# A change to a kernel

A Trainium2 kernel in raw Bass. Each change is traced through the code before it is run; then its result is given, and at the end why.

## The inputs

From the reference program:

~~~python
D_MODEL = 1024
BATCH = 1
SEQ = 128
DEPTH = 2
DEC_BATCH = 1
DEC_SEQ = 512
PAST_LEN = 128
GRID_W = 64
EPS = 1e-6
Q_BLOCK = 128
DA_H = 4
DA_HD = 64
DA_W = DA_H * 2 * DA_HD
ROPE_BASE = 10000.0
SSM_H = 8
SSM_P = 64
SSM_G = 2
SSM_HG = SSM_H // SSM_G
SSM_N = 128
SSM_DI = SSM_H * SSM_P
SSM_CHUNK = 128
CONV_W = 5
CONV_CH = SSM_DI + 2 * SSM_G * SSM_N
NA_H = 8
NA_HD = 64
NA_W = NA_H * NA_HD
WIN_R = 8
WIN_C = 16
QB_C = 16
IN_SIZES = (DA_W, DA_W, DA_W, SSM_DI, CONV_CH, 2 * SSM_H, NA_W, NA_W, NA_W)
IN_W = 3 * DA_W + SSM_DI + CONV_CH + 2 * SSM_H + 3 * NA_W
N_EXPERTS = 32
TOP_K = 4
EXPERT_FF = 128
SHARED_FF = 256
ROUTE_SCALE = 2.5
kernel_name = "hybrid_diffusion_trunk_step"
~~~

The reference program's inputs, by name, type and shape:

~~~text
x_prompt: float32 [1, 128, 1024]
x_sample: float32 [1, 512, 1024]
c: float32 [1, 1024]
cache_da_k: float32 [1, 2, 4, 128, 2, 64]
cache_da_v: float32 [1, 2, 4, 128, 128]
cache_na_k: float32 [1, 2, 8, 128, 64]
cache_na_v: float32 [1, 2, 8, 128, 64]
state_ssm_f: float32 [1, 2, 8, 64, 128]
state_ssm_b: float32 [1, 2, 8, 64, 128]
c_ctx: float32 [1024]
w_ada: float32 [2, 1024, 6144]
b_ada: float32 [2, 6144]
g_pre1: float32 [2, 1024]
g_post1: float32 [2, 1024]
g_pre2: float32 [2, 1024]
g_post2: float32 [2, 1024]
w_in: float32 [2, 1024, 4624]
w_gate: float32 [2, 1024, 3072]
da_lambda: float32 [2, 4, 64]
da_subln: float32 [2, 128]
ssm_conv_w: float32 [2, 5, 1024]
ssm_conv_b: float32 [2, 1024]
ssm_dt_bias: float32 [2, 2, 8]
ssm_a_log: float32 [2, 2, 8]
ssm_d: float32 [2, 8]
ssm_norm: float32 [2, 512]
na_rpb: float32 [2, 8, 15, 31]
w_br_da: float32 [2, 512, 1024]
w_br_ssm: float32 [2, 512, 1024]
w_br_na: float32 [2, 512, 1024]
w_out: float32 [2, 1024, 1024]
w_router: float32 [2, 1024, 32]
b_router: float32 [2, 32]
w_e_gate: float32 [2, 32, 1024, 128]
w_e_up: float32 [2, 32, 1024, 128]
w_e_down: float32 [2, 32, 128, 1024]
w_s_gate: float32 [2, 1024, 256]
w_s_up: float32 [2, 1024, 256]
w_s_down: float32 [2, 256, 1024]
~~~

## The kernel

This version passes the check below. Parts that the changes do not touch are left out, as marked.

~~~python
import math
from contextlib import ExitStack
import concourse.bass as bass
import numpy as np
from concourse import mybir
F32 = mybir.dt.float32
ALU = mybir.AluOpType
ACT = mybir.ActivationFunctionType
AX = mybir.AxisListType
P = 128
D = 1024
KT = D // P
DEPTH = 2
CTX = 128
LAT = 512
TOK = CTX + LAT
TILES = TOK // P
PAST = 128
# ... lines 19 to 21 left out
DA_H, DA_HD = 4, 64
NA_H, NA_HD = 8, 64
# ... lines 24 to 26 left out
WIN_R, WIN_C, QB_C = 8, 16, 16
NBLK = GRID_W // QB_C
# ... lines 29 to 32 left out
RPB_ROW = RPB_FRONT + RPB_R * WCOLS + 32
NE, TOP_K, FF, SFF = 32, 4, 128, 256
ROUTE_SCALE = 2.5
SEC = 512
# ... lines 37 to 63 left out
MOD_OF = {0: 0, 1: 1, 3: 2, 4: 3}
# ... lines 65 to 72 left out
def shape_constants():
# ... lines 74 to 91 left out
    rope = np.concatenate([np.cos(ang), np.sin(ang)], axis=1).astype(np.float32)
# ... lines 93 to 99 left out
    lam = np.zeros((DEPTH, P, 2), np.float32)
# ... lines 101 to 108 left out
        self.sem, self.n = sem, 0
# ... lines 110 to 127 left out
def load_section(cx, sp, L, i, first=False):
# ... lines 129 to 135 left out
    def fm(src, a, b, dst):
        sp.dma_start(dst, src[bass.ds(L, 1), :, a:b].rearrange("l (p k) n -> p (l k) n", k=KT)).then_inc(
# ... lines 138 to 145 left out
    elif kind == "br":
        src = w[{"a": "w_br_da", "s": "w_br_ssm", "n": "w_br_na"}[which]]
        sp.dma_start(slot.rearrange("p (k n) -> p k n", k=4),
                     src[bass.ds(L, 1)].rearrange("l (k p) n -> p (l k) n", p=P)).then_inc(lay.ring_full[s], 16)
# ... lines 150 to 162 left out
def project_fm(cx, pe, wide, c, lat, ctx, hT=None, kt_n=KT):
# ... lines 164 to 173 left out
class AdaJob:
    def __init__(self, cx, name, L, which, banks, fold_bank, slot, tmp, row):
        self.cx, self.L, self.which, self.banks, self.fold_bank = cx, L, which, banks, fold_bank
# ... lines 177 to 187 left out
    def load(self, eng, i):
        if i < len(self.which):
            a = self.which[i] * SEC
            eng.dma_start(self.slot[:, :].rearrange("p (k n) -> p k n", k=KT),
                          self.cx.w["w_ada"][self.L, :, a:a + SEC].rearrange("(p k) n -> p k n", k=KT)).then_inc(
# ... lines 193 to 216 left out
    def take(self, act, i):
# ... lines 218 to 227 left out
        if not self.is_gate(i):
            act.wait_ge(self.out, i + 1)
            section, half = self.which[i] // 2, self.which[i] % 2
            to = self.cx.mod_parts[self.L, MOD_OF[section]].rearrange("(j g) d -> g j d", g=2)
            for g in range(2):
                act.dma_start(to[g, :, half * SEC:(half + 1) * SEC], self.tmp[g:P:32, i % 2, :]).then_inc(
                    self.stored[i % 2], 16)
    def take_fold(self, act, i):
# ... lines 236 to 244 left out
        act.dma_start(self.cx.gate_rows[self.L, section // 3, :, half * SEC:(half + 1) * SEC], self.row).then_inc(
# ... lines 246 to 273 left out
        self.bias = tile[:, 128:144].rearrange("p (i k) -> p i k", i=2)
# ... lines 275 to 286 left out
    step = cx.vlink
# ... lines 288 to 297 left out
def load_gate(cx, sp, L, sub, gate, bias, gain, done):
# ... lines 299 to 302 left out
    sp.dma_start(bias, w["b_ada"][L:L + 1, section * D:(section + 1) * D].broadcast_to([P, D])).then_inc(done, 16)
    sp.dma_start(gain, w[("g_post1", "g_post2")[sub]][L:L + 1].broadcast_to([P, D])).then_inc(done, 16)
def finish_gate(cx, dve, gate, bias, gain):
    step = cx.vlink
# ... lines 307 to 312 left out
def stage_first(nc, cx):
    w = cx.w
    L = 0
    with ExitStack() as st:
        def sb(name, shape):
            return st.enter_context(nc.sbuf_tensor(name, shape, F32))
# ... lines 319 to 324 left out
        sem = cx.sem
        ps = cx.ps
# ... lines 327 to 371 left out
        def _(act):
# ... lines 373 to 377 left out
            for t in range(TILES):
                act.activation(xn[:, t, :], x[:, t, :], ACT.Square, accum_out=ms[:, 0, t:t + 1]).then_inc(
                    sem("squares_ready"), 1)
            act.wait_ge(sem("squares_ready"), TILES)
            act.activation(ms[:, 1, :], ms[:, 0, :], ACT.Sqrt, scale=1.0 / D, bias=cx.eps[:, :]).then_inc(
# ... lines 383 to 387 left out
            for k in range(KT):
                act.wait_ge(sem("xnT_ready"), k + 1)
                act.activation(cx.hT[:, k, CTX:TOK], ps[:, k % 4, :], ACT.Identity, scale=cx.mod_scale[:, 0, k, 1:2],
                               bias=cx.mod_shift[:, 0, k, 1:2]).then_inc(sem("h_lat_ready"), 1)
# ... lines 392 to 417 left out
def stage_ssm(nc, cx, L):
    w = cx.w
    sem = cx.sem
    LE, GT, GE, LT, ONES = cx.le, cx.gt, cx.ge, cx.lt, cx.ones
    with ExitStack() as st:
        def sb(name, shape):
            return st.enter_context(nc.sbuf_tensor(f"{name}_{L}", shape, F32))
# ... lines 425 to 451 left out
        ps = cx.ps
# ... lines 453 to 501 left out
        def _(pe):
# ... lines 503 to 569 left out
            pe.transpose(ps[:, 7, 0:52], rows[0:52, :], cx.ident[0:52, 0:52]).then_inc(sem("cols_turned"), 1)
# ... lines 571 to 618 left out
            pe.transpose(ps[0:2 * TILES * SSM_H, 3, 0:P], own[:, :], cx.ident).then_inc(sem("sums_turned"), 1)
# ... lines 620 to 674 left out
            for m in range(4):
# ... lines 676 to 678 left out
                for t in range(TILES):
                    out = ps[:, 2 + m % 2, 0:P] if t == 0 else ps[:, m % 2, tok(t - 1)]
                    ins = pe.transpose(out, xs[:, t, m * P:(m + 1) * P], cx.ident)
                ins.then_inc(sem("ossm_turned"), 1)
        @block.scalar
        def _(act):
# ... lines 685 to 724 left out
            act.activation(dv[:, 2], dv[:, 1], ACT.Exp, scale=-1.0)
            act.activation(hb[:, 1, :], hb[:, 1, :], ACT.Exp).then_inc(sem("dt_exp"), 1)
# ... lines 727 to 756 left out
            act.activation(dec[:, :, :, :].rearrange("p n t h -> p (n t h)"), ps[:, 6, 0:240], ACT.Exp).then_inc(
# ... lines 758 to 778 left out
            def squares(t):
# ... lines 780 to 782 left out
                for g in range(SSM_G):
                    act.activation(xdd[:, t % 2, g * 256:(g + 1) * 256], xs[:, t, g * 256:(g + 1) * 256],
                                   ACT.Square, accum_out=st2[:, 0, 2 * t + g:2 * t + g + 1]).then_inc(
                        sem("y_squares"), 1)
            for t in range(TILES):
                for d in range(2):
# ... lines 789 to 792 left out
                    for h in range(SSM_H):
                        c = (d * TILES + t) * SSM_H + h
                        ins = act.activation(mt[:, n % 3, h, :], sums[:, n % 2, h, :], ACT.Relu, scale=-1.0,
                                             bias=own[:, c:c + 1])
# ... lines 797 to 801 left out
                    act.activation(falls, falls, ACT.Exp, scale=-1.0).then_inc(sem("seg_exp"), 1)
                    if t and d == 0:
                        gate_lat(2 + t)
                    elif t:
# ... lines 806 to 810 left out
            act.activation(st2[:, 1, :], st2[:, 0, :], ACT.Sqrt, scale=1.0 / 256, bias=cx.eps[:, :]).then_inc(
# ... lines 812 to 845 left out
        def _(dve):
# ... lines 847 to 886 left out
            step(dve, dve.reciprocal(dv[:, 6], dv[:, 5]))
# ... lines 888 to 952 left out
            step(dve, dve.reciprocal(st2[:, 2, :], st2[:, 1, :]))
# ... lines 954 to 962 left out
def stage_mix_s(nc, cx, L):
    sem = cx.sem
    ps = cx.ps
    with ExitStack() as st:
# ... lines 967 to 971 left out
        def _(pe):
            wide = section_ready(cx, pe, ("br", "s")).rearrange("p (k n) -> p k n", k=4)
            for m in range(KT):
# ... lines 975 to 977 left out
                project_fm(cx, pe, wide, slice(m * P, (m + 1) * P), ps[:, b, :], ps[:, b + 1, 0:P], cx.oT, 4).then_inc(
# ... lines 979 to 982 left out
        def _(dve):
            for m in range(KT):
                b = 2 * (m % 4)
                to = cx.mixT[:, m, :]
                dve.wait_ge(sem("mix_s_mm"), m + 1)
                dve.scalar_tensor_tensor(out=to[:, CTX:TOK], in0=to[:, CTX:TOK], scalar=1.0, in1=ps[:, b, :],
                                         op0=ALU.add, op1=ALU.mult)
                dve.scalar_tensor_tensor(out=to[:, 0:CTX], in0=to[:, 0:CTX], scalar=1.0, in1=ps[:, b + 1, 0:P],
# ... lines 991 to 993 left out
def stage_mix(nc, cx, L, n, branch, g0):
    sem = cx.sem
    ps = cx.ps
# ... lines 997 to 999 left out
    first, second = slice(0, HALF), slice(HALF, TOK)
    with ExitStack() as st:
        def sb(name, shape):
            return st.enter_context(nc.sbuf_tensor(f"{name}{n}_{L}", shape, F32))
# ... lines 1004 to 1016 left out
        def weights(eng, q):
            wide = section_ready(cx, eng, ("gate", g0 + q // 2)).rearrange("p (k n) -> p k n", k=KT)
            a = slice((q % 2) * 2 * P, (q % 2) * 2 * P + P)
            b = slice((q % 2) * 2 * P + P, (q % 2) * 2 * P + 2 * P)
# ... lines 1021 to 1147 left out
def stage_da(nc, cx, L):
    w = cx.w
    sem = cx.sem
    ps = cx.ps
    KW = TOK + PAST
    units = [(t, h) for t in range(1, TILES) for h in range(DA_H)]
    with ExitStack() as st:
        def sb(name, shape):
            return st.enter_context(nc.sbuf_tensor(f"{name}_{L}", shape, F32))
        qT = sb("da_qT", [P, DA_H, TOK])
# ... lines 1158 to 1180 stand in the diff
                         cx.late[:, 0:2, 0:SEC], cx.late[0:2, 2, 0:SEC])
        else:
            ada = NoJob()
        block = st.enter_context(nc.Block())
        @block.sync
        def _(sp):
            sp.dma_start(stage[:, :, :], w["cache_da_k"].rearrange("o l h n t d -> (o l) h n (t d)")[
                bass.ds(L, 1)].rearrange("o h n d -> n (o h) d")).then_inc(sem("da_cache_k"), 16)
            sp.dma_start(v[:, 1, :].rearrange("p (h d) -> p h d", h=DA_H),
                         w["cache_da_v"].rearrange("o l h n d -> (o l) h n d")[bass.ds(L, 1)].rearrange(
                             "o h n d -> n (o h) d")).then_inc(sem("da_cache_v"), 16)
            sp.dma_start(rope[:, :, :].rearrange("p a b -> p (a b)"), w["k_rope"]).then_inc(sem("da_small"), 16)
            sp.dma_start(sub[:, :], w["da_subln"][bass.ds(L, 1)].broadcast_to([P, P])).then_inc(sem("da_small"), 16)
            sp.dma_start(lam[:, :, :].rearrange("p a b -> p (a b)"),
                         w["da_lambda"].rearrange("l a b -> l (a b)")[bass.ds(L, 1)].broadcast_to(
                             [P, 4 * DA_HD])).then_inc(sem("da_small"), 16)
# ... lines 1197 to 1200 left out
            sp.dma_start(cx.new_da_k.rearrange("o l h n t d -> (o l) h n (t d)")[bass.ds(L, 1)].rearrange(
                "o h n d -> n (o h) d"), stage[:, :, :]).then_inc(sem("da_stored"), 16)
            sp.wait_ge(sem("da_v_out"), 1)
            sp.dma_start(cx.new_da_v.rearrange("o l h n d -> (o l) h n d")[bass.ds(L, 1)].rearrange(
                "o h n d -> n (o h) d"), v[:, 0, :].rearrange("p (h d) -> p h d", h=DA_H)).then_inc(
                sem("da_stored"), 16)
            sp.wait_ge(sem("da_stored"), 32)
# ... lines 1208 to 1215 stand in the diff
                q, m = n < 4, n % 4
                wide = section_ready(cx, pe, ("in", "dq" if q else "dk")).rearrange("p (k n) -> p k n", k=KT)
                if n >= 2:
                    pe.wait_ge(sem("da_lat_out"), n - 1)
                    pe.wait_ge(sem("da_ctx_out"), n - 1)
                c = slice(m * P, (m + 1) * P)
                project_fm(cx, pe, wide, c, ps[:, n % 2, :], ps[:, 2 + n % 2, 0:P]).then_inc(sem("da_mm"), 1)
# ... lines 1223 to 1225 left out
                if n >= 2:
                    src = (qT if n - 2 < 4 else kT)[:, (n - 2) % 4, -LAT:]
                    if n >= 4:
                        pe.wait_ge(sem("da_sin"), n - 3)
                    pe.matmul(ps[:, 4 + n % 2, :], cx.rot, src, start=True, stop=True).then_inc(sem("da_rot"), 1)
# ... lines 1231 to 1233 left out
            def turn_caches():
# ... lines 1235 to 1237 left out
                for h in range(DA_H):
                    ins = pe.transpose(ps[:, 2, h * P:(h + 1) * P], stage[:, h, :], cx.ident)
                ins.then_inc(sem("da_kc_turned"), 1)
                for h in range(DA_H):
                    ins = pe.transpose(ps[:, 3, h * P:(h + 1) * P], kT[:, h, 0:CTX], cx.ident)
                ins.then_inc(sem("da_kc_turned"), 1)
            def ctx_scores():
                for h in range(DA_H):
                    for m in range(2):
                        part = slice(64 * m, 64 * m + 64)
                        ins = pe.matmul(ps[:, m, h * P:(h + 1) * P], qT[part, h, 0:CTX], kT[part, h, 0:CTX], start=True,
                                        stop=True)
                        if h == DA_H - 1:
                            ins.then_inc(sem("da_c_scores"), 1)
            def ctx_turn():
                pe.wait_ge(sem("da_c_ready"), 1)
                pe.wait_ge(sem("da_kc_out"), 1)
                for h in range(DA_H):
                    ins = pe.transpose(ps[:, 2, h * P:(h + 1) * P], ce[:, 0, h, :], cx.ident)
                ins.then_inc(sem("da_c_turned"), 1)
            def ctx_values():
# ... lines 1259 to 1261 left out
                for h in range(DA_H):
# ... lines 1263 to 1267 left out
            for t in range(TILES):
# ... lines 1269 to 1276 left out
                if t < 2:
# ... lines 1278 to 1280 left out
                    pe.matmul(ps[:, 4 + n % 2, :], cx.rot, kT[:, n - 6, -LAT:], start=True, stop=True).then_inc(
# ... lines 1282 to 1287 left out
                if t == 3:
                    ctx_values()
            pe.wait_ge(sem("da_v_mm"), TILES)
            pe.sem_inc(cx.ring_free, 1)
            pe.wait_ge(sem("da_c_exp"), 2 * DA_H)
            pe.wait_ge(sem("da_kc_out"), 1)
            pe.wait_ge(sem("da_roped"), 8)
# ... lines 1295 to 1319 stand in the diff
                for c in range(5):
                    ins = pe.matmul(ps[:, 7, 256:384], aT[:, c, :], v[:, c + 1, h * P:(h + 1) * P], start=(c == 0),
                                    stop=(c == 4))
# ... lines 1323 to 1331 stand in the diff
            values(len(units) - 1)
            def turn_out(h, t):
                out = ps[:, 4 + h // 2, (h % 2) * P:(h % 2 + 1) * P] if t == 0 else ps[:, h, tok(t - 1)]
                return pe.transpose(out, o[:, t, h * P:(h + 1) * P], cx.ident)
            pe.wait_ge(sem("da_exp"), 2 * len(units))
            pe.wait_ge(sem("da_normed"), 1)
            for h in range(DA_H):
# ... lines 1339 to 1341 left out
            for h in range(DA_H):
                turn_out(h, TILES - 1).then_inc(sem("oda_turned"), 1)
        @block.scalar
        def _(act):
            ada.load(act, 0)
            for n in range(8):
                act.wait_ge(sem("da_mm"), n + 1)
                dst = qT if n < 4 else kT
                act.activation(dst[:, n % 4, -LAT:], ps[:, n % 2, :], ACT.Copy,
                               scale=DA_HD ** -0.5 if n < 4 else 1.0).then_inc(sem("da_lat_out"), 1)
# ... lines 1352 to 1357 left out
            act.activation(ls[:, 2:4], ls[:, 0:2], ACT.Exp).then_inc(sem("da_lam_exp"), 1)
# ... lines 1359 to 1364 left out
            act.activation(kT[:, :, CTX:CTX + PAST], ps[:, 2, :].rearrange("p (h n) -> p h n", h=DA_H),
                           ACT.Copy).then_inc(sem("da_kc_out"), 1)
            for m in range(2):
                act.wait_ge(sem("da_c_max"), m + 1)
                for h in range(DA_H):
                    act.activation(ce[:, m, h, :], ps[:, m, h * P:(h + 1) * P], ACT.Exp, bias=cnm[:, m, h:h + 1],
                                   accum_out=csm[:, m, h:h + 1]).then_inc(sem("da_c_exp"), 1)
# ... lines 1372 to 1377 left out
            def evacuate(u):
                act.wait_ge(sem("da_turned"), u + 1)
                if u:
                    act.wait_ge(sem("da_o_mm"), u)
                else:
                    act.wait_ge(sem("da_c_mm"), 1)
                act.activation(aT[:, 1:5, :].rearrange("p c q -> p (c q)"), ps[:, 6, :], ACT.Copy)
# ... lines 1385 to 1400 stand in the diff
                    act.wait_ge(sem("da_squares"), t * DA_H)
                else:
                    act.wait_ge(sem("da_c_taken"), 1)
                    act.wait_ge(sem("da_roped"), 8)
                for h in range(DA_H):
                    act.activation(rt[:, 0, h * P:(h + 1) * P], o[:, t, h * P:(h + 1) * P], ACT.Square,
                                   accum_out=ss[:, 0, t * DA_H + h:t * DA_H + h + 1]).then_inc(sem("da_squares"), 1)
            def root(a, b):
# ... lines 1409 to 1423 stand in the diff
                if u % DA_H == 1 and u > DA_H:
                    squares(u // DA_H)
            squares(TILES - 1)
            root(TILES - 1, TILES)
            for h in range(DA_H):
                act.wait_ge(sem("oda_turned"), h + 1)
                act.activation(cx.oT[:, h, CTX:TOK], ps[:, h, :], ACT.Copy).then_inc(sem("oda_lat"), 1)
        @block.vector
        def _(dve):
            step = cx.vlink
            def rope_chunk(n):
                x = (qT if n < 4 else kT)[:, n % 4, -LAT:]
                dve.wait_ge(sem("da_rot"), n + 1)
                r = rt[:, n % 2, :]
                dve.tensor_tensor(r, ps[:, 4 + n % 2, :], rope[:, 1, :], ALU.mult).then_inc(sem("da_sin"), 1)
                step(dve, dve.tensor_tensor(x, x, rope[:, 0, :], ALU.mult))
                dve.tensor_tensor(x, x, r, ALU.add).then_inc(sem("da_roped"), 1)
            dve.wait_ge(sem("da_small"), 64)
            step(dve, dve.tensor_tensor(lam[:, 0:4:2, :], lam[:, 0:4:2, :], lam[:, 1:4:2, :], ALU.mult))
            dve.tensor_reduce(ls[:, 0:2], lam[:, 0:4:2, :], AX.X, ALU.add).then_inc(sem("da_lam_sums"), 1)
            for n in range(8):
                dve.wait_ge(sem("da_mm"), n + 1)
                dve.tensor_scalar((qT if n < 4 else kT)[:, n % 4, 0:CTX], ps[:, 2 + n % 2, 0:P],
                                  DA_HD ** -0.5 if n < 4 else 1.0, None, ALU.mult).then_inc(sem("da_ctx_out"), 1)
# ... lines 1448 to 1450 left out
            for m in range(2):
                dve.wait_ge(sem("da_c_scores"), m + 1)
                dve.tensor_reduce(cnm[:, m, :], ps[:, m, :].rearrange("p (h k) -> p h k", h=DA_H), AX.X, ALU.max,
                                  negate=True).then_inc(sem("da_c_max"), 1)
            dve.wait_ge(sem("da_lam_exp"), 1)
            step(dve, dve.tensor_tensor(ls[:, 4:5], ls[:, 3:4], ls[:, 2:3], ALU.subtract))
            step(dve, dve.tensor_tensor(ls[:, 5:6], ls[:, 4:5], lk[:, 0:1], ALU.subtract))
# ... lines 1458 to 1462 left out
            dve.wait_ge(sem("da_c_exp"), 2 * DA_H)
            step(dve, dve.reciprocal(crc, csm))
            step(dve, dve.tensor_tensor(cco, csm[:, 0, :], crc[:, 1, :], ALU.mult))
            step(dve, dve.tensor_scalar(cco, cco, ls[:, 5:6], None, ALU.mult))
            for h in range(DA_H):
                ins = dve.scalar_tensor_tensor(out=ce[:, 0, h, :], in0=ce[:, 1, h, :], scalar=cco[:, h:h + 1],
                                               in1=ce[:, 0, h, :], op0=ALU.mult, op1=ALU.add)
            ins.then_inc(sem("da_c_ready"), 1)
            dve.wait_ge(sem("da_c_mm"), 1)
            dve.tensor_tensor(o[:, 0, :].rearrange("p (h d) -> p h d", h=DA_H),
                              ps[:, 3, :].rearrange("p (h d) -> p h d", h=DA_H), spread(crc[:, 0, :], 2, P),
                              ALU.mult).then_inc(sem("da_c_taken"), 1)
# ... lines 1475 to 1494 stand in the diff
                dve.tensor_scalar(o[:, t, h * P:(h + 1) * P], ps[:, 7, 256:384], rc[:, u % 2, 0:1], None,
                                  ALU.mult).then_inc(sem("da_o_out"), 1)
            def norm(tiles, n):
                cols = slice(DA_H * tiles[0], DA_H * (tiles[-1] + 1))
                dve.wait_ge(sem("da_rms"), n)
                step(dve, dve.reciprocal(ss[:, 2, cols], ss[:, 1, cols]))
                for t in tiles:
                    for h in range(DA_H):
                        x = o[:, t, h * P:(h + 1) * P]
                        ins = dve.scalar_tensor_tensor(out=x, in0=x, scalar=ss[:, 2, t * 4 + h:t * 4 + h + 1],
                                                       in1=sub[:, :], op0=ALU.mult, op1=ALU.mult)
# ... lines 1506 to 1516 stand in the diff
            take(len(units) - 1)
            norm(range(TILES - 1, TILES), 2)
            for h in range(DA_H):
                dve.wait_ge(sem("oda_turned"), h + 1)
                dve.tensor_copy(cx.oT[:, h, 0:CTX], ps[:, 4 + h // 2, (h % 2) * P:(h % 2 + 1) * P]).then_inc(sem("oda_ctx"), 1)
def stage_na(nc, cx, L):
    w = cx.w
    sem = cx.sem
    ps = cx.ps
    KW = TOK + PAST
    ALLK = NKEY + PAST
    units = [(b, h) for b in range(1, 1 + NBLK) for h in range(NA_H)]
    NPAIR = NA_H // 2
    with ExitStack() as st:
        def sb(name, shape):
            return st.enter_context(nc.sbuf_tensor(f"{name}_{L}", shape, F32))
        qT = sb("na_qT", [P, 4, TOK])
        kT = sb("na_kT", [P, 4, KW])
# ... lines 1535 to 1539 left out
        bias = sb("na_bias", [P, 2, ALLK])
# ... lines 1541 to 1550 left out
        nmx = sb("na_nmx", [P, 4])
        sm = sb("na_sm", [P, 2, NA_H])
        rc = sb("na_rc", [P, 2, NA_H])
        if L + 1 < DEPTH:
            ada = AdaJob(cx, "ada_n", L + 1, (8, 9, 10, 11), (4,), 5, sb("na_ada_w", [P, KT * SEC]),
                         cx.late[:, 0:2, 0:SEC], cx.late[0:2, 2, 0:SEC])
# ... lines 1557 to 1563 left out
        def load_raw(eng, n):
            b, h = units[n]
            at = h * RPB_ROW + RPB_FRONT + col0(b - 1) - QB_C * (b - 1)
            src = bass.AP(tensor=cx.rpb_scratch.tensor, offset=L * (NA_H * RPB_ROW) + at,
                          ap=[[WCOLS, ROWS], [1, QB_C], [1, NKEY]])
            eng.dma_start(raw[:, n % 4, :], src).then_inc(sem(f"na_raw{n % 4}"), 16)
# ... lines 1570 to 1604 left out
        def _(pe):
# ... lines 1606 to 1614 left out
            for c in range(4):
                ins = pe.transpose(ps[:, 7, c * P:(c + 1) * P],
                                   stage[:, 2 * c:2 * c + 2, :].rearrange("p h d -> p (h d)"), cx.ident)
# ... lines 1618 to 1634 left out
            def ctx_scores(c):
# ... lines 1636 to 1641 left out
                for x in range(2):
                    part = slice(64 * x, 64 * x + 64)
                    pe.matmul(ps[:, 6 + x, 0:P], qT[part, c, 0:CTX], kT[part, c, 0:CTX], start=True, stop=True).then_inc(
                        sem("na_c_scores"), 1)
            def ctx_turn(c):
                pe.wait_ge(sem("na_c_exp"), 2 * c + 2)
                for x in range(2):
                    ins = pe.transpose(ps[:, 6, (1 + x) * P:(2 + x) * P], cpr[:, x, :], cx.ident)
# ... lines 1650 to 1657 left out
            def scores(g):
                b, h = units[2 * g]
                if g >= 2:
                    pe.wait_ge(sem("na_s_read"), 2 * g - 2)
                else:
                    pe.wait_ge(sem("na_lat_out"), 7 + g)
                    pe.wait_ge(sem("na_ctx_out"), 7 + g)
                c = h // 2
                q = [qT[64 * x:64 * x + 64, c, tok(b)] for x in range(2)]
                k = [kT[64 * x:64 * x + 64, c, :] for x in range(2)]
                out = [ps[:, s_bank(2 * g + x), :] for x in range(2)]
                j = b - 1
                for x in range(2):
                    pe.matmul(out[x][:, 0:NKEY], q[x],
                              grid(k[x][:, CTX + PAST:KW])[:, :, col0(j):col0(j) + WCOLS], start=True, stop=True)
                for x in range(2):
                    pe.matmul(out[x][:, NKEY:ALLK], q[x], k[x][:, CTX:CTX + PAST], start=True,
                              stop=True).then_inc(sem("na_scores"), 1)
            for n in range(8):
# ... lines 1677 to 1681 left out
                if n == 7:
                    scores(0)
# ... lines 1684 to 1696 left out
            def turn_new_keys():
                for c in range(4):
                    ins = pe.transpose(ps[:, 4, c * P:(c + 1) * P], kT[:, c, 0:CTX], cx.ident)
                ins.then_inc(sem("na_kc_turned"), 1)
            def turn(u):
# ... lines 1702 to 1704 left out
                elif u == 0:
                    pe.wait_ge(sem("na_k_staged"), 1)
                for c in range(3):
                    ins = pe.transpose(ps[:, 4 + u % 2, c * P:(c + 1) * P], pr[:, u % 2, c * P:(c + 1) * P], cx.ident)
                ins.then_inc(sem("na_turned"), 1)
            def values(u):
                b, h = units[u]
# ... lines 1712 to 1715 left out
                c = slice(h * 64, (h + 1) * 64)
# ... lines 1717 to 1721 left out
            def output(b):
# ... lines 1723 to 1727 left out
                src = o[:, b % 2, :] if b else oc
                for c in range(4):
                    ins = pe.transpose(ps[:, 7, c * P:(c + 1) * P], src[:, c * P:(c + 1) * P], cx.ident)
# ... lines 1731 to 1735 left out
            for u in range(len(units)):
                if u % 2 == 0 and u + 2 < len(units):
                    scores(u // 2 + 1)
# ... lines 1739 to 1747 left out
            values(len(units) - 1)
            output(NBLK)
        @block.scalar
        def _(act):
            ada.load(act, 0)
            for t in range(TILES):
                act.wait_ge(sem("na_v_mm"), t + 1)
                dst = v0[:, 0, :] if t == 0 else vlo[:, t - 1, :]
                act.activation(dst, ps[:, 6 + t % 2, :], ACT.Copy).then_inc(sem("na_v_out"), 1)
            act.wait_ge(sem("na_kc_turned"), 1)
            act.activation(kT[:, :, CTX:CTX + PAST], ps[:, 7, :].rearrange("p (h n) -> p h n", h=4),
                           ACT.Copy).then_inc(sem("na_kc_out"), 1)
            def ctx_exps(c):
                for x in range(2):
# ... lines 1762 to 1765 left out
                    act.activation(cpr[:, x, :], ps[:, 6 + x, 0:P], ACT.Exp, bias=cnm[:, h:h + 1],
                                   accum_out=csm[:, h:h + 1]).then_inc(sem("na_c_exp"), 1)
# ... lines 1768 to 1773 left out
            for n in range(8):
# ... lines 1775 to 1783 left out
                else:
                    act.activation(kT[:, c, -LAT:], ps[:, 1, :], ACT.Copy).then_inc(sem("na_lat_out"), 1)
# ... lines 1786 to 1795 left out
            for u, (b, h) in enumerate(units):
# ... lines 1797 to 1801 left out
                act.activation(pr[:, u % 2, :], pr[:, u % 2, :], ACT.Exp, bias=nmx[:, u % 4:u % 4 + 1],
                               accum_out=sm[:, b % 2, h:h + 1]).then_inc(sem("na_exp"), 1)
# ... lines 1804 to 1810 left out
            evacuate(len(units) - 1)
        @block.vector
        def _(dve):
            step = cx.vlink
            for x in range(2):
                ins = dve.memset(bias[:, x, NKEY:ALLK], 0.0)
            step(dve, ins)
            def ctx_maxima(c):
                for x in range(2):
                    h = 2 * c + x
                    dve.wait_ge(sem("na_c_scores"), 2 * c + x + 1)
                    dve.tensor_reduce(cnm[:, h:h + 1], ps[:, 6 + x, 0:P], AX.X, ALU.max, negate=True).then_inc(
                        sem("na_c_max"), 1)
            def ctx_take(c):
                pair = slice(2 * c, 2 * c + 2)
                dve.wait_ge(sem("na_c_mm"), c + 1)
                dve.wait_ge(sem("na_c_exp"), 2 * c + 2)
                step(dve, dve.reciprocal(crc[:, pair], csm[:, pair]))
# ... lines 1829 to 1833 left out
            def maxima(u):
                b, h = units[u]
                dve.wait_ge(sem("na_scores"), u + 1)
                if u >= 4:
                    dve.wait_ge(sem("na_exp"), u - 3)
                n = u
                dve.wait_ge(sem(f"na_raw{n % 4}"), 16 * (n // 4 + 1))
                dve.tensor_tensor(bias[:, u % 2, 0:NKEY], raw[:, n % 4, :], mask[:, b - 1, :], ALU.add).then_inc(
                    sem("na_bias_ready"), 1)
                dve.wait_ge(sem("na_bias_ready"), n + 1)
                if u >= 2:
                    dve.wait_ge(sem("na_turned"), u - 1)
                dve.tensor_tensor_reduce(out=pr[:, u % 2, :], in0=ps[:, s_bank(u), 0:ALLK], in1=bias[:, u % 2, :],
                                         scale=1.0, scalar=-3.0e38, op0=ALU.add, op1=ALU.max,
                                         accum_out=mx[:, u % 4:u % 4 + 1]).then_inc(sem("na_s_read"), 1)
                dve.wait_ge(sem("na_s_read"), n + 1)
                dve.tensor_scalar(nmx[:, u % 4:u % 4 + 1], mx[:, u % 4:u % 4 + 1], -1.0, None, ALU.mult).then_inc(
                    sem("na_max"), 1)
            for n in range(8):
                if n >= 2 and n % 2 == 0:
                    ctx_maxima(n // 2 - 1)
                if n == 7:
                    dve.wait_ge(sem("na_mask"), 16)
                    maxima(0)
                dve.wait_ge(sem("na_ctx_mm"), n + 1)
                dve.tensor_scalar((qT, kT)[n % 2][:, n // 2, 0:CTX], ps[:, 2 + n % 2, 0:P],
# ... lines 1860 to 1866 left out
            def take(b):
                step(dve, dve.reciprocal(rc[:, b % 2, :], sm[:, b % 2, :]))
# ... lines 1869 to 1872 left out
                dve.tensor_tensor(o[:, b % 2, :].rearrange("p (h d) -> p h d", h=NA_H),
                                  ps[:, 6, :].rearrange("p (h d) -> p h d", h=NA_H),
                                  spread(rc[:, b % 2, :], 2, NA_HD), ALU.mult).then_inc(sem("na_o_out"), 1)
            def spill(b):
                dve.wait_ge(sem("ona_turned"), b + 1)
                src = ps[:, 7, :].rearrange("p (c q) -> p c q", c=4)
                for c in range(4):
                    if b == 0:
                        dst, s = cx.oT[:, c, 0:CTX], src[:, c, :]
                    else:
                        dst = grid(cx.oT[:, c, CTX:TOK])[:, :, QB_C * (b - 1):QB_C * b]
                        s = reverse(src[:, c, :].rearrange("p (r q) -> p r q", r=ROWS), 1, 2)
                    ins = dve.tensor_copy(dst, s)
                ins.then_inc(sem("ona_out"), 1)
            for u, (b, h) in enumerate(units):
                if u:
                    maxima(u)
# ... lines 1890 to 1897 left out
            dve.wait_ge(sem("na_o_mm"), len(units))
            dve.wait_ge(sem("na_exp"), len(units))
            take(NBLK)
            spill(NBLK)
def stage_tail(nc, cx, L, m, x):
    w = cx.w
    sem = cx.sem
    ps = cx.ps
    with ExitStack() as st:
        def sb(name, shape, dt=F32):
            return st.enter_context(nc.sbuf_tensor(f"{name}_{L}", shape, dt))
# ... lines 1909 to 1948 left out
        before = old[:, 4 * D + TOP_K * TILES * NE:4 * D + (TOP_K + 1) * TILES * NE].rearrange("p (t e) -> p t e", t=TILES)
# ... lines 1950 to 2060 left out
        def _(pe):
# ... lines 2062 to 2182 left out
            def turn_hidden(n, i):
                b = n % 2
                pe.wait_ge(sem("tile_hid"), at(n + 1, i))
                pe.transpose(ps[:, 2 + b, 2 * P:3 * P], hid[:, b, :], cx.ident).then_inc(sem("hid_turned"), 1)
# ... lines 2187 to 2218 left out
        def _(act):
            def rows_low(t):
                act.wait_ge(sem("rows_low_turned"), t + 1)
                act.activation(xn[:, t, 0:SEC], ps[:, 6, :], ACT.Copy).then_inc(sem("rows_low_out"), 1)
# ... lines 2223 to 2231 left out
            for t in range(TILES):
# ... lines 2233 to 2236 left out
                act.activation(xn[:, t, :].rearrange("p (b n) -> p b n", b=2), ps[:, b:b + 2, :], ACT.Square,
                               accum_out=ms[:, 0, t:t + 1]).then_inc(sem("mixed_sq"), 1)
                act.wait_ge(sem("mixed_sq"), t + 1)
                act.activation(ms[:, 1, t:t + 1], ms[:, 0, t:t + 1], ACT.Sqrt, scale=1.0 / D,
                               bias=cx.eps4[:, :]).then_inc(sem("mixed_rms"), 1)
# ... lines 2242 to 2246 left out
                act.activation(xn[:, t, :], x[:, t, :], ACT.Square, accum_out=ms[:, 3, t:t + 1]).then_inc(
                    sem("n2_sq"), 1)
                act.wait_ge(sem("n2_sq"), t + 1)
                act.activation(ms[:, 4, t:t + 1], ms[:, 3, t:t + 1], ACT.Sqrt, scale=1.0 / D,
                               bias=cx.eps[:, :]).then_inc(sem("n2_rms"), 1)
# ... lines 2252 to 2277 left out
            def result(n, i):
# ... lines 2279 to 2281 left out
                act.activation(y[:, b, 0:SEC], ps[:, 4 + 2 * b, :], ACT.Copy).then_inc(sem("y_low"), 1)
# ... lines 2283 to 2301 left out
        def _(dve):
# ... lines 2303 to 2311 left out
            def rows_high(t):
                dve.wait_ge(sem("rows_high_turned"), t + 1)
                dve.tensor_copy(xn[:, t, SEC:D], ps[:, 6, :]).then_inc(sem("rows_high_out"), 1)
# ... lines 2315 to 2418 left out
            dve.tensor_reduce(ids[:, 1:2], pick[:, 0, 1, :], AX.X, ALU.add).then_inc(sem("ids_ready"), 1)
# ... lines 2420 to 2480 left out
            def result(n, i):
# ... lines 2482 to 2484 left out
                dve.tensor_copy(y[:, b, SEC:D], ps[:, 5 + 2 * b, :]).then_inc(sem("y_high"), 1)
# ... lines 2486 to 2496 left out
def stage_combine(nc, cx, L, m, x):
    sem = cx.sem
    ps = cx.ps
# ... lines 2500 to 2502 left out
    with ExitStack() as st:
        def sb(name, shape):
            return st.enter_context(nc.sbuf_tensor(f"{name}_{L}", shape, F32))
# ... lines 2506 to 2561 left out
        def _(act):
            def square_rows(t):
                act.wait_ge(sem("co_done"), t + 1)
                act.activation(junk[:, t, :], acc[:, t, :], ACT.Square, accum_out=fs[:, 0, t:t + 1]).then_inc(
                    sem("co_sq"), 1)
                act.wait_ge(sem("co_sq"), t + 1)
                act.activation(fs[:, 1, t:t + 1], fs[:, 0, t:t + 1], ACT.Sqrt, scale=1.0 / D,
                               bias=cx.eps[:, :]).then_inc(sem("co_rms"), 1)
            def square_x(t):
# ... lines 2571 to 2573 left out
                act.activation(junk[:, t, :], x[:, t, :], ACT.Square, accum_out=fs[:, 3, t:t + 1]).then_inc(
                    sem("n1_sq"), 1)
                act.wait_ge(sem("n1_sq"), t + 1)
                act.activation(fs[:, 4, t:t + 1], fs[:, 3, t:t + 1], ACT.Sqrt, scale=1.0 / D,
                               bias=cx.eps[:, :]).then_inc(sem("n1_rms"), 1)
# ... lines 2579 to 2603 left out
        def _(sp):
# ... lines 2605 to 2619 left out
            for t in range(TILES):
                x_ready(sp, t)
                dst = cx.y_prompt[0] if t == 0 else cx.y_sample[0, tok(t - 1), :]
                sp.dma_start(dst, x[:, t, :]).then_inc(sem("x_stored"), 16)
            sp.wait_ge(sem("x_stored"), 16 * TILES)
        @block.vector
        def _(dve):
# ... lines 2627 to 2662 left out
            def norm(t):
# ... lines 2664 to 2667 left out
                dve.tensor_scalar(rdiag[:, t, :], cx.ident, fs[:, 5, t:t + 1], None, ALU.mult).then_inc(
# ... lines 2669 to 2698 left out
def trunk(nc, w, outs):
    cx = Cx()
    cx.layer = 0
    cx.w = w
    (cx.y_prompt, cx.y_sample, cx.new_da_k, cx.new_da_v, cx.new_na_k, cx.new_na_v, cx.new_ssm_f,
     cx.new_ssm_b) = outs
    cx.v_scratch = nc.dram_tensor("v_scratch", [LAT, 512], F32, kind="Internal").ap()
    cx.h_rows = nc.dram_tensor("h_rows", [TOK, D], F32, kind="Internal").ap()
    cx.y_rows = nc.dram_tensor("y_rows", [TOP_K * TOK + 4, D], F32, kind="Internal").ap()
    cx.gate_rows = nc.dram_tensor("gate_rows", [DEPTH, 2, 2, D], F32, kind="Internal").ap()
    cx.mod_parts = nc.dram_tensor("mod_parts", [DEPTH, 4, 8, D], F32, kind="Internal").ap()
    cx.sum_rows = nc.dram_tensor("sum_rows", [DEPTH, 2 * TILES * SSM_H, P], F32, kind="Internal").ap()
    cx.rpb_scratch = nc.dram_tensor("rpb_scratch", [DEPTH * NA_H, RPB_ROW], F32, kind="Internal").ap()
    with ExitStack() as st:
        def sb(name, shape):
            return st.enter_context(nc.sbuf_tensor(name, shape, F32))
        base = sb("base", [P, 7 * P])
        cx.fold = sb("fold", [P, 32])
        cx.eps = sb("eps", [P, 1])
        cx.eps4 = sb("eps4", [P, 1])
        cx.ring = sb("ring", [P, SLOTS, 4096])
        cx.hT = sb("hT", [P, KT, TOK])
        cx.mod_scale = sb("mod_scale", [P, 2, KT, 2])
        cx.mod_shift = sb("mod_shift", [P, 2, KT, 2])
        cx.csT = sb("csT", [P, KT, 32])
        cx.ps = st.enter_context(nc.psum_tensor("ps", [P, 8, 512], F32))
        cx.ident, cx.rot, cx.le, cx.gt, cx.ge, cx.lt, cx.ones = (base[:, n * P:(n + 1) * P] for n in range(7))
        half_sems = {}
        def sem(name):
            if name in cx.shared_sems:
                return cx.shared_sems[name]
            if name not in half_sems:
                half_sems[name] = cx.half.enter_context(nc.semaphore(f"{name}_{cx.layer}"))
            return half_sems[name]
        cx.lay = []
# ... lines 2734 to 2739 left out
        cx.passed = []
        cx.shared_sems = {}
# ... lines 2742 to 2749 left out
        cx.clear_passed = clear_passed
        cx.sem = sem
# ... lines 2752 to 2773 left out
        for L in range(DEPTH):
# ... lines 2775 to 2779 left out
            with ExitStack() as mid:
                cx.late = mid.enter_context(nc.sbuf_tensor(f"late_{L}", [P, 4, XPW], F32))
                cx.oT = cx.late[:, :, 0:TOK]
                cx.mixT = mid.enter_context(nc.sbuf_tensor(f"mixT_{L}", [P, KT, TOK], F32))
# ... lines 2784 to 2850 left out
~~~

## The check

Each version is built for the chip and then run in the instruction-level simulator with its race detector on. The run must end, and the outputs must be finite and agree with the reference within bounds. A version can fail by a data race, a semaphore race, a deadlock, NaN or inf, wrong values, a read of memory that it has not written, or a refusal by the build. The simulator fills memory that was never written with NaN and refuses most reads of bytes that still belong to an earlier tile. The race detector takes semaphore waits and drains, with what follows from them, as order. Queue order serves between TensorE's matmuls and transposes, except in the row-tile case below; on another engine it does not order a compute instruction's write after an earlier compute instruction's read, whatever the distance. It also counts as data races, when nothing orders them, two engines on one PSUM bank and 32-partition quadrant, reads included; two matmuls from different row tiles of one tiling mode into one bank and quadrant; and two Pool instructions in which different Q7 cores both read or both write the same 16 partitions, the cores being counted from each operand's start partition. A wait on an engine's compute instruction covers its earlier compute instructions. Most reads of SBUF or PSUM bytes last written under another tensor's name are refused, padding included.

## Change 1, to the kernel above

~~~diff
--- before.py
+++ after.py
@@ -1158,23 +1158,24 @@
         kT = sb("da_kT", [P, DA_H, KW])
         v = sb("da_v", [P, TILES + 1, 512])
         stage = sb("da_stage", [P, DA_H, P])
-        rope = sb("da_rope", [P, 2, LAT])
         rt = sb("da_rt", [P, 2, LAT])
-        e = sb("da_e", [P, 2, 2, PAST + LAT])
+        e_all = sb("da_e", [P, 3, 2, PAST + LAT])
+        early = e_all[:, 2, :, :].rearrange("p m k -> p (m k)")
+        rope = early[:, 0:2 * LAT].rearrange("p (a n) -> p a n", a=2)
+        lam = early[:, 2 * LAT:2 * LAT + 4 * DA_HD].rearrange("p (a n) -> p a n", a=4)
         aT = sb("da_aT", [P, 5, P])
         o = sb("da_o", [P, TILES, 512])
         sub = sb("da_sub", [P, P])
-        lam = sb("da_lam", [P, 4, DA_HD])
         lk = sb("da_lk", [P, 2])
         ls = sb("da_ls", [P, 8])
         nmx = sb("da_nmx", [P, 2, 2])
-        sm = sb("da_sm", [P, 2, 2])
+        sm = sb("da_sm", [P, 3, 2])
         rc = sb("da_rc", [P, 2, 2])
         co = sb("da_co", [P, 2])
         ss = sb("da_ss", [P, 3, 20])
         cst = sb("da_cst", [P, 7, DA_H])
         cnm, csm, crc, cco = cst[:, 0:2, :], cst[:, 2:4, :], cst[:, 4:6, :], cst[:, 6, :]
-        ce = e[:, 0, :, 0:DA_H * P].rearrange("p m (h k) -> p m h k", h=DA_H)
+        ce = e_all[:, 0, :, 0:DA_H * P].rearrange("p m (h k) -> p m h k", h=DA_H)
         caT = aT[:, 0:DA_H, :]
         if L + 1 < DEPTH:
             ada = AdaJob(cx, "ada_d", L + 1, (0, 1, 2, 3, 6, 7, 4, 5), (6,), 7, sb("da_ada_w", [P, KT * SEC]),
@@ -1208,8 +1209,15 @@
         @block.gpsimd
         def _(pool):
             cx.clear_passed(pool)
-        def s_banks(n):
-            return 2 * (n % 3)
+            for u in range(len(units)):
+                pool.wait_ge(sem("da_co"), u + 1)
+                e0, e1 = e_all[:, u % 3, 0, :], e_all[:, u % 3, 1, :]
+                pool.scalar_tensor_tensor(out=e0, in0=e1, scalar=co[:, u % 2:u % 2 + 1], in1=e0, op0=ALU.mult,
+                                          op1=ALU.add).then_inc(sem("da_a_ready"), 1)
+        KEYS = PAST + LAT
+        def score_map(u, m):
+            unit = ps[:, 3 * (u % 2):3 * (u % 2) + 3, :].rearrange("p b n -> p (b n)")
+            return unit[:, 0:KEYS] if m == 0 else unit[:, 3 * SEC - KEYS:3 * SEC]
         @block.tensor
         def _(pe):
             for n in range(8):
@@ -1295,25 +1303,26 @@
             pe.wait_ge(sem("da_v_out"), TILES)
             def scores(u):
                 t, h = units[u]
-                if u:
-                    pe.wait_ge(sem("da_exp"), 2 * u - 1)
+                if u >= 2:
+                    pe.wait_ge(sem("da_exp"), 2 * u - 2)
                 q = [qT[64 * m:64 * m + 64, h, tok(t)] for m in range(2)]
-                k = [kT[64 * m:64 * m + 64, h, :] for m in range(2)]
-                b = [s_banks(2 * u + m) for m in range(2)]
+                k = [kT[64 * m:64 * m + 64, h, CTX:CTX + KEYS] for m in range(2)]
+                to = [score_map(u, m) for m in range(2)]
                 if u == 0:
                     pe.wait_ge(sem("da_c_taken"), 1)
-                for m in range(2):
-                    pe.matmul(ps[:, b[m], 0:320], q[m], k[m][:, CTX:CTX + 320], start=True, stop=True)
-                for m in range(2):
-                    pe.matmul(ps[:, b[m] + 1, 0:320], q[m], k[m][:, CTX + 320:CTX + 640], start=True,
-                              stop=True).then_inc(sem("da_scores"), 1)
+                short, long = slice(0, KEYS - SEC), slice(KEYS - SEC, KEYS)
+                pe.matmul(to[0][:, 0:SEC], q[0], k[0][:, 0:SEC], start=True, stop=True)
+                pe.matmul(to[1][:, short], q[1], k[1][:, short], start=True, stop=True)
+                pe.matmul(to[0][:, SEC:KEYS], q[0], k[0][:, SEC:KEYS], start=True, stop=True).then_inc(
+                    sem("da_scores"), 1)
+                pe.matmul(to[1][:, long], q[1], k[1][:, long], start=True, stop=True).then_inc(sem("da_scores"), 1)
             def turn(u):
                 pe.wait_ge(sem("da_a_ready"), u + 1)
                 for c in range(1, 5):
-                    pe.transpose(ps[:, 6, (c - 1) * P:c * P], e[:, u % 2, 0, c * P:(c + 1) * P], cx.ident)
+                    pe.transpose(ps[:, 6, (c - 1) * P:c * P], e_all[:, u % 3, 0, c * P:(c + 1) * P], cx.ident)
                 if u:
                     pe.wait_ge(sem("da_o_out"), u)
-                pe.transpose(ps[:, 7, 0:P], e[:, u % 2, 0, 0:P], cx.ident).then_inc(sem("da_turned"), 1)
+                pe.transpose(ps[:, 7, 0:P], e_all[:, u % 3, 0, 0:P], cx.ident).then_inc(sem("da_turned"), 1)
             def values(u):
                 t, h = units[u]
                 pe.wait_ge(sem("da_aT_out"), u + 1)
@@ -1323,9 +1332,10 @@
                 ins.then_inc(sem("da_o_mm"), 1)
             pe.wait_ge(sem("da_cache_v"), 16)
             scores(0)
+            scores(1)
             for u in range(len(units)):
-                if u + 1 < len(units):
-                    scores(u + 1)
+                if u + 2 < len(units):
+                    scores(u + 2)
                 if u:
                     values(u - 1)
                 turn(u)
@@ -1385,16 +1395,15 @@
                 act.activation(aT[:, 0, :], ps[:, 7, 0:P], ACT.Copy).then_inc(sem("da_aT_out"), 1)
             def exps(u, m):
                 n = 2 * u + m
-                if u >= 2:
-                    act.wait_ge(sem("da_turned"), u - 1)
+                if u >= 3:
+                    act.wait_ge(sem("da_turned"), u - 2)
+                elif u == 2:
+                    act.wait_ge(sem("da_roped"), 8)
                 else:
                     act.wait_ge(sem("da_c_turned"), 1)
                 act.wait_ge(sem("da_max"), n + 1)
-                b = s_banks(n)
-                src = ps[:, b:b + 2, 0:320]
-                dst = e[:, u % 2, m, :].rearrange("p (x k) -> p x k", x=2)
-                act.activation(dst, src, ACT.Exp, bias=nmx[:, u % 2, m:m + 1],
-                               accum_out=sm[:, u % 2, m:m + 1]).then_inc(sem("da_exp"), 1)
+                act.activation(e_all[:, u % 3, m, :], score_map(u, m), ACT.Exp, bias=nmx[:, u % 2, m:m + 1],
+                               accum_out=sm[:, u % 3, m:m + 1]).then_inc(sem("da_exp"), 1)
             def squares(t):
                 if t:
                     act.wait_ge(sem("da_o_out"), t * DA_H)
@@ -1409,15 +1418,17 @@
                 act.wait_ge(sem("da_squares"), b * DA_H)
                 act.activation(ss[:, 1, a * DA_H:b * DA_H], ss[:, 0, a * DA_H:b * DA_H], ACT.Sqrt,
                                scale=1.0 / (2 * DA_HD), bias=cx.eps[:, :]).then_inc(sem("da_rms"), 1)
-            exps(0, 0)
-            exps(0, 1)
+            for u in range(2):
+                exps(u, 0)
+                exps(u, 1)
             for u in range(len(units)):
-                if u + 1 < len(units):
-                    exps(u + 1, 0)
-                    exps(u + 1, 1)
-                else:
+                if u + 2 < len(units):
+                    exps(u + 2, 0)
+                elif u + 1 == len(units):
                     root(0, TILES - 1)
                 evacuate(u)
+                if u + 2 < len(units):
+                    exps(u + 2, 1)
                 if u == 2:
                     squares(0)
                     ada.settle(act)
@@ -1475,20 +1486,20 @@
             def maxima(u, m):
                 n = 2 * u + m
                 dve.wait_ge(sem("da_scores"), n + 1)
-                b = s_banks(n)
-                if n >= 4:
+                if m:
+                    dve.wait_ge(sem("da_exp"), n)
+                elif n >= 4:
                     dve.wait_ge(sem("da_exp"), n - 3)
-                dve.tensor_reduce(nmx[:, u % 2, m:m + 1], ps[:, b:b + 2, 0:320], AX.XY, ALU.max, negate=True).then_inc(sem("da_max"), 1)
+                dve.tensor_reduce(nmx[:, u % 2, m:m + 1], score_map(u, m), AX.X, ALU.max, negate=True).then_inc(
+                    sem("da_max"), 1)
             def combine(u):
                 dve.wait_ge(sem("da_exp"), 2 * u + 2)
                 if u >= 2:
                     dve.wait_ge(sem("da_o_out"), u - 1)
-                step(dve, dve.reciprocal(rc[:, u % 2, :], sm[:, u % 2, :]))
-                e0, e1 = e[:, u % 2, 0, :], e[:, u % 2, 1, :]
-                step(dve, dve.tensor_scalar(co[:, u % 2:u % 2 + 1], sm[:, u % 2, 0:1], rc[:, u % 2, 1:2], ls[:, 5:6],
-                                            ALU.mult, ALU.mult))
-                dve.scalar_tensor_tensor(out=e0, in0=e1, scalar=co[:, u % 2:u % 2 + 1], in1=e0, op0=ALU.mult,
-                                         op1=ALU.add).then_inc(sem("da_a_ready"), 1)
+                    dve.wait_ge(sem("da_a_ready"), u - 1)
+                step(dve, dve.reciprocal(rc[:, u % 2, :], sm[:, u % 3, :]))
+                dve.tensor_scalar(co[:, u % 2:u % 2 + 1], sm[:, u % 3, 0:1], rc[:, u % 2, 1:2], ls[:, 5:6],
+                                  ALU.mult, ALU.mult).then_inc(sem("da_co"), 1)
             def take(u):
                 t, h = units[u]
                 dve.wait_ge(sem("da_o_mm"), u + 1)
@@ -1506,11 +1517,13 @@
                 ins.then_inc(sem("da_normed"), 1)
             maxima(0, 0)
             maxima(0, 1)
+            maxima(1, 0)
             for u in range(len(units)):
                 combine(u)
                 if u + 1 < len(units):
-                    maxima(u + 1, 0)
                     maxima(u + 1, 1)
+                if u + 2 < len(units):
+                    maxima(u + 2, 0)
                 if u:
                     take(u - 1)
             norm(range(TILES - 1), 1)
~~~

### Trace

1. Hunks in order.
 - SBUF: `rope` and `lam` become views of slot 2 of `e_all` [P, 3, 2, 640]; `sm` gets three slots; `ce` now views slot 0 of `e_all`.
 - Pool: a loop waits `da_co`, writes e0 of slot u%3 and increments `da_a_ready`. `score_map` replaces `s_banks`: unit u uses banks 3(u%2) to 3(u%2)+2.
 - `scores`: waits `da_exp` 2u-2 from u=2; four matmuls into two maps.
 - `turn`: reads slot u%3.
 - PE loop: runs two units ahead.
 - `exps`: slot u%3, waits `da_turned` u-2, or `da_roped` 8 for u=2.
 - ACT loop: exps of u+2 placed around `evacuate(u)`.
 - `maxima`/`combine`: new `da_exp` waits, `da_co` on DVE, the last multiply-add moved to Pool.
 - DVE loop: reordered.

2. Early views. `early` has 2*640 = 1280 columns. `rope` takes 0:1024 and `lam` takes 1024:1280, so they fill it exactly and stay disjoint. Both DMAs write under the name `da_e`, and DVE waits `da_small` 64 before reading. Can exp(2,0) overwrite them too soon? It waits `da_roped` 8. That count comes from DVE's last rope add, after the `lam` multiply and reduce on the same engine. A wait on a compute instruction covers the engine's earlier compute instructions, so both uses are done.

3. Slots of `e_all`. exps(3) writes slot 0 after `da_turned` 1, which is turn(0), the last reader of that slot. Pool's read of e1 precedes it, because turn(0) waits `da_a_ready` 1. exps(0) writes slot 0 over `ce` after `da_c_turned` 1. That transpose follows `da_c_ready`, so DVE's reads of `ce` are over. exps(1) has slot 1 to itself. For a middle trip, exps(10) writes slot 1 after `da_turned` 8, which is turn(7), and 7%3 = 1. These hold.

4. Small tiles. `sm` slot u%3 is rewritten by exps(u+3) after `da_turned` u+1, which follows `da_co` u+1, so DVE has read it. `co` column u%2 is rewritten by combine(u) after `da_a_ready` u-1, meaning Pool finished unit u-2. `nmx[u%2, 0]` is rewritten after `da_exp` 2u-3, the exp of (u-2, 0). The m=1 column waits 2u+1, which is beyond the exp of (u-2, 1). `rc` is also read by `take(u-2)`, on DVE itself, whose completion `da_o_out` u-1 is waited on. All close.

5. Pool operands. e0, e1 and `co` are SBUF, so the Trainium skill's bar on GpSimd touching PSUM is not reached. Consecutive units use different slots, and every operand starts at partition 0, so each core keeps its own partitions.

6. Can the longer lookahead lock up? At trip u, PE issues scores(u+2) after `da_exp` 2u+2, the exp of (u, 1). ACT issued that one two trips earlier, after evacuate(u-2). exps(u+2, 0) needs `da_turned` u and `da_max` 2u+5. maxima(u+2, 0) follows maxima(u+1, 1), which waits `da_exp` 2u+3, the exp of (u+1, 0), issued before exps(u+1, 1). For u=0: scores 0 and 1 issue; maxima(0,0), exp(0,0), maxima(0,1), exp(0,1), maxima(1,0), exp(1,0); combine(0), maxima(1,1), exp(1,1); scores(2) passes at 2. turn(0) waits Pool, which waits combine(0). At the last unit, 15, no lookahead remains and `root(0, TILES - 1)` runs once. No cycle appears in the printed waits.

7. Banks against the readers. With KEYS = 640, for even u, map 0 is columns 0:640, i.e. bank 0 and bank 1 columns 0:128. Map 1 is columns 896:1536, i.e. bank 1 columns 384:512 and bank 2. So bank 1 holds parts of both maps. Can DVE reading map 1 meet ACT reading map 0 there? maxima(u,1) waits `da_exp` 2u+1, so exp(u,0) is done. Can maxima(u,0) meet a PE write in bank 1? It waits `da_scores` 2u+1, put on the third matmul; the fourth writes only bank 2. With two units on disjoint bank triples, this side is ordered.

8. Now the PE writes among themselves. `q = [qT[64 * m:64 * m + 64, h, tok(t)] for m in range(2)]`: map 0 contracts over partitions 0-63 and map 1 over partitions 64-127. Both have K=64 and M=128, so with these start partitions they are two different row tiles of one tiling mode. The issue order for u=0 is:
 - matmul 1, row tile 0: `to[0][:, 0:SEC]`, bank 0;
 - matmul 2, row tile 64: `to[1][:, short]`, short = 0:128, columns 896:1024, bank 1 columns 384:512;
 - matmul 3, row tile 0: `to[0][:, SEC:KEYS]`, columns 512:640, bank 1 columns 0:128;
 - matmul 4, row tile 64: `to[1][:, long]`, bank 2.
 Matmuls 2 and 3 write bank 1 in all four quadrants, since M=128. Is anything between them? The lines are adjacent and carry no wait; matmul 2 carries no increment at all.

9. Does queue order save the pair? The Trainium skill's PSUM page says that different row tiles may not access one PSUM bank at the same time, that software must synchronise them, and that two such writes raise a collision. Its TensorE page says that matmuls complete in program order, but also that row tiles run concurrently, starting about 4 ns apart; completion order does not keep their writes apart. The columns being disjoint does not help, because the collision goes by bank and quadrant. The removed code kept each map in its own pair of banks: `b = [s_banks(2 * u + m) for m in range(2)]`, for u=0 banks 0-1 and 2-3. So it had no such pair. The new packing creates one in every unit: bank 1 for even u and bank 4 for odd u.

10. Accumulation bits. Each matmul has start=True and none accumulates, so clearing the shared bank's bits loses no partial sum. Wrong values do not follow from that.

11. Weighing. The SBUF reuse, the Pool handoff and the semaphore counts close. Matmuls 2 and 3 of `scores` form an unordered pair from two row tiles in one bank and quadrant. It is present from scores(0) on every schedule. The forecast is a data race of the PSUM bank kind, met at the first unit of `stage_da`.

Verdict before the run: it fails with a data race (chance of passing: 4 in 100).

### Result

The version was refused by the build.

~~~text
ValueError: I-2019: Engine Pool is invalid for TensorScalarPtr instruction. Must be DVE. A scalar_tensor_tensor runs only on the Vector engine (DVE), and the compiler refuses the program. Use nc.vector.scalar_tensor_tensor
  line 2861, in kernel: trunk(nc, w, outs)
  line 2803, in trunk: stage_da(nc, cx, L)
  line 1209, in stage_da: @block.gpsimd
  line 1215, in _: pool.scalar_tensor_tensor(out=e0, in0=e1, scalar=co[:, u % 2:u % 2 + 1], in1=e0, op0=ALU.mult,
~~~

## Trying a fix

The message refuses a TensorScalarPtr instruction on engine Pool; line 1215 is the `pool.scalar_tensor_tensor` that change 1 moved from DVE. Step 5 checked only its operands' memory and partitions, not the opcode. The repair must keep the handoff with an instruction that Pool accepts. Two `tensor_tensor` calls serve, with `co` broadcast by `spread`; a `tensor_scalar` with a pointer might meet the same refusal. The add reads the product, so a wait separates them, and `da_a_ready` then counts two per unit. No other printed Pool line has the slip. Behind the refusal stands the race of step 8: matmuls 2 and 3 of `scores`. Matmul 2 needs an increment that PE awaits before matmul 3, so `da_scores` counts three per unit.

~~~diff
--- before.py
+++ after.py
@@ -1212,7 +1212,9 @@
             for u in range(len(units)):
                 pool.wait_ge(sem("da_co"), u + 1)
-                e0, e1 = e_all[:, u % 3, 0, :], e_all[:, u % 3, 1, :]
-                pool.scalar_tensor_tensor(out=e0, in0=e1, scalar=co[:, u % 2:u % 2 + 1], in1=e0, op0=ALU.mult,
-                                          op1=ALU.add).then_inc(sem("da_a_ready"), 1)
+                e0, e1 = e_all[:, u % 3, 0:1, :], e_all[:, u % 3, 1:2, :]
+                pool.tensor_tensor(e1, e1, spread(co[:, u % 2:u % 2 + 1], 2, PAST + LAT), ALU.mult).then_inc(
+                    sem("da_a_ready"), 1)
+                pool.wait_ge(sem("da_a_ready"), 2 * u + 1)
+                pool.tensor_tensor(e0, e0, e1, ALU.add).then_inc(sem("da_a_ready"), 1)
         KEYS = PAST + LAT
         def score_map(u, m):
@@ -1313,10 +1315,11 @@
                 short, long = slice(0, KEYS - SEC), slice(KEYS - SEC, KEYS)
                 pe.matmul(to[0][:, 0:SEC], q[0], k[0][:, 0:SEC], start=True, stop=True)
-                pe.matmul(to[1][:, short], q[1], k[1][:, short], start=True, stop=True)
+                pe.matmul(to[1][:, short], q[1], k[1][:, short], start=True, stop=True).then_inc(sem("da_scores"), 1)
+                pe.wait_ge(sem("da_scores"), 3 * u + 1)
                 pe.matmul(to[0][:, SEC:KEYS], q[0], k[0][:, SEC:KEYS], start=True, stop=True).then_inc(
                     sem("da_scores"), 1)
                 pe.matmul(to[1][:, long], q[1], k[1][:, long], start=True, stop=True).then_inc(sem("da_scores"), 1)
             def turn(u):
-                pe.wait_ge(sem("da_a_ready"), u + 1)
+                pe.wait_ge(sem("da_a_ready"), 2 * u + 2)
                 for c in range(1, 5):
                     pe.transpose(ps[:, 6, (c - 1) * P:c * P], e_all[:, u % 3, 0, c * P:(c + 1) * P], cx.ident)
@@ -1486,5 +1489,5 @@
             def maxima(u, m):
                 n = 2 * u + m
-                dve.wait_ge(sem("da_scores"), n + 1)
+                dve.wait_ge(sem("da_scores"), 3 * u + m + 2)
                 if m:
                     dve.wait_ge(sem("da_exp"), n)
@@ -1497,5 +1500,5 @@
                 if u >= 2:
                     dve.wait_ge(sem("da_o_out"), u - 1)
-                    dve.wait_ge(sem("da_a_ready"), u - 1)
+                    dve.wait_ge(sem("da_a_ready"), 2 * u - 2)
                 step(dve, dve.reciprocal(rc[:, u % 2, :], sm[:, u % 3, :]))
                 dve.tensor_scalar(co[:, u % 2:u % 2 + 1], sm[:, u % 3, 0:1], rc[:, u % 2, 1:2], ls[:, 5:6],
~~~

Pool now issues only `tensor_tensor`, and the wait at 2u+1 orders the product before the add. The wait at 3u+1 orders matmul 2 before matmul 3, while `maxima(u, 0)` still starts only after both writes to the shared bank. All printed waits on the two recounted semaphores match. Risks left are the broadcast operand on Pool, the left-out body of `spread`, and a left-out wait on either count. They seem small, so a pass is likely. Chance of passing: 80 in 100.

The patched version passed the check.

The run confirms that the refusal is gone and that the patched program passes with the new waits; it was not run on a chip. The handoff to Pool, the two-unit lookahead and the packing stay. The patch cures the refusal. No run tested the `scores` hunk alone, so the race is not proven. Given up: the fused call, and the overlap of matmuls 1 and 2 with matmuls 3 and 4, though matmul 4 writes another bank.

## Why change 1 failed

The rule that decides the case comes from the build: `scalar_tensor_tensor` runs on the Vector engine alone. It is a matter of the instruction and its engine, so no wait or operand could satisfy it. Before the change the line stood in `combine` as `dve.scalar_tensor_tensor`.

The second fault, predicted by the trace but shown by no run, falls under the check's row-tile rule: matmuls from different row tiles of one tiling mode into one bank and quadrant need an order beyond the queue. Within a unit, each map's own pair of banks supplied the separation before.

On a chip. The build refuses this version, so no program exists and nothing reaches a chip.

The trace in hindsight. What step 5 states holds, but it left a gap. It tested the new Pool instruction for PSUM operands and for cores sharing partitions, and did not ask whether Pool takes `scalar_tensor_tensor` at all. Every other printed use of that call is on `dve`; the diff's one use on `pool` was the place to doubt. Step 11 then counted the Pool handoff as closed and wrongly forecast a run-time race, though a refusal by the build comes before any run.

Steps 8 and 9 found a pair that the check's row-tile rule counts as a race, but the refused version never ran, so no run showed it. In the patched version `pe.wait_ge(sem("da_scores"), 3 * u + 1)` stands between the two matmuls.

To carry over. When a change moves an instruction to another engine, check first that the engine accepts that instruction, before its operands and waits; `scalar_tensor_tensor` is Vector-only by the builder's message.
